# A change to a kernel

A Trainium2 kernel in raw Bass. Each change is traced through the code before it is run; then its result is given, and at the end why.

## The inputs

From the reference program:

~~~python
D_MODEL = 1024
BATCH = 1
SEQ = 512
DEPTH = 1
HG_HEADS = 8
HG_DK = 128
HG_DV = 128
HG_CHUNK = 64
RET_HEADS = 4
RET_DK = 256
RET_DV = 512
RET_CHUNK = 128
ROPE_BASE = 10000.0
PEER_HEADS = 8
PEER_NKEYS = 128
PEER_N_EXPERTS = PEER_NKEYS * PEER_NKEYS
PEER_QDIM = 256
PEER_HALF = PEER_QDIM // 2
PEER_TOPK = 16
PEER_BLOCK = 128
NORM_EPS = 1e-6
IN_SIZES = (HG_HEADS * HG_DK, HG_HEADS * HG_DK, HG_HEADS * HG_DV, HG_HEADS * HG_DV,
            RET_HEADS * RET_DK, RET_HEADS * RET_DK, RET_HEADS * RET_DV, RET_HEADS * RET_DV,
            D_MODEL, D_MODEL)
IN_WIDTH = (2 * HG_HEADS * HG_DK + 2 * HG_HEADS * HG_DV + 2 * RET_HEADS * RET_DK
            + 2 * RET_HEADS * RET_DV + 2 * D_MODEL)
CHUNK = 64
Q_BLOCK = 128
MIX = D_MODEL
W_LRU = MIX // 2
LRU_BLOCKS = 8
LRU_BW = W_LRU // LRU_BLOCKS
LRU_C = 8.0
CONV_A = 4
SB_HEADS = 4
SB_DH = MIX // 4 // SB_HEADS
SB_W = SB_HEADS * SB_DH
DF_HEADS = 4
DF_DV = MIX // 4 // DF_HEADS
DF_DQK = DF_DV // 2
CONV_FF = 3
def setup_inputs(seed=0):
    out = dict(first_inputs(seed))
    for name, value in second_inputs(seed + 1).items():
        if name != "x":
            out[name + "_2"] = value
    return out
def setup_inputs(seed=0):
    import zlib
    import numpy as np
    out = dict(_drawn_inputs(seed))
    spreads = {}
    factors = {'hg_norm_w': 3.133,
     'norm1_g_2': 3.236,
     'conv_a_b_2': 8.264,
     'b_rgate_2': 35.489,
     'b_igate_2': 33.208,
     'lam_k1_2': 8.0,
     'subln_g_2': 28.252,
     'norm2_g_2': 11.278,
     'conv_ff_b_2': 23.251,
     'final_g_2': 22.973}
    for name, (base, spread) in spreads.items():
        noise = np.random.default_rng([zlib.crc32(name.encode()), seed]).standard_normal(out[name].shape)
        drawn = base * np.exp(spread * noise) if base else spread * noise
        out[name] = __import__('jax').numpy.asarray(drawn.astype(out[name].dtype))
    for name, factor in factors.items():
        out[name] = (out[name] * factor).astype(out[name].dtype)
    return out
~~~

## The kernel

This version passes the check below. Parts that the changes do not touch are left out, as marked.

~~~python
import numpy as np
import concourse.bass as bass
from concourse import mybir
F32 = mybir.dt.float32
F32R = mybir.dt.float32r
U32 = mybir.dt.uint32
ACT = mybir.ActivationFunctionType
ALU = mybir.AluOpType
AX = mybir.AxisListType
P = 128
D = 1024
T = 512
KT = D // P
TT = T // P
EPS = 1e-6
HG_HEADS, HG_DK = 8, 128
RET_HEADS, RET_DK, RET_DV = 4, 256, 512
PEER_HEADS, TOPK, NKEYS = 8, 16, 128
# ... lines 19 to 21 left out
GROUP = 32
LEAD_TILES, TURN_AT = 14, 12
LOT_TILES = (4, 4, 4, 4, 4, 4, 2, 2)
TOKENS_PER_BATCH = 4
HOTS = 4
STAGED_TOKENS = 64
LOTS = P // STAGED_TOKENS
# ... lines 29 to 35 left out
PLAIN_BANK = (0, 1, 5, 6, 0, 1)
# ... lines 37 to 48 left out
TAB = {}
# ... lines 50 to 59 left out
RAW = 4
class Count:
    def __init__(self, eng, passed):
        self.eng, self.passed, self.base, self.loops = eng, passed, {}, []
    def alone(self):
        if self.loops:
            self.eng.sem_inc(self.passed, 1)
    def due(self, sem, n=1, back=0):
        self.base[sem.name] = self.base.get(sem.name, 0) + n
        value = least = self.base[sem.name] - back
        for reg, deltas, first in self.loops:
            step = deltas.get(sem.name, 0)
            if step:
                value = value + reg * step
                least += step * first
        assert least >= 0 or isinstance(value, int), sem.name
        return max(value, 0) if isinstance(value, int) else value
    def once(self, body, *args):
        before = dict(self.base)
        body(*args)
        self.delta = {s: v - before.get(s, 0) for s, v in self.base.items() if v != before.get(s, 0)}
    def loop(self, first, end, body):
        start, delta = dict(self.base), self.delta
        self.alone()
        self.base = {s: v - first * delta.get(s, 0) for s, v in start.items()}
        with self.eng.Fori(first, end) as i:
            self.loops.append((i, delta, first))
            body(i)
            self.loops.pop()
        self.base = {s: v + (end - first) * delta.get(s, 0) for s, v in start.items()}
    def repeat(self, n, body):
        self.once(body, 0)
        if n > 1:
            self.loop(1, n, body)
def build(nc, x, weights, vectors, tables, keys, lru_gates, out):
    top = nc.sbuf_base + (-nc.sbuf_base) % 64
    limit = nc.sbuf_usable_end
    def place(name, shape, at, dtype=F32):
        size = int(np.prod(shape[1:])) * 4
        assert top + at + size <= limit, (name, top + at + size, limit)
        return nc.alloc_sbuf_tensor_at(name, shape, dtype, offset=top + at)
    KB = 1024
    w_raw = place("w_raw", [P, RAW, 1024], 0)
    w_hi = place("w_hi", [P, 2, 1024], 16 * KB, F32R)
    w_lo = place("w_lo", [P, 2, 1024], 24 * KB, F32R)
    h_hi = place("h_hi", [P, KT, T], 32 * KB, F32R)
    h_lo = place("h_lo", [P, KT, T], 48 * KB, F32R)
    X0 = 64 * KB
    resid = place("resid", [P, KT, T], X0)
    SMALL = 80 * KB
    rstd = place("rstd", [P, T], SMALL)
    sq = place("sq", [P, 2, T], SMALL + 2 * KB)
    tmp = place("tmp", [P, 2, T], SMALL + 6 * KB)
# ... lines 113 to 120 left out
    A0 = TAB0 + 4 * TAB["cos"][0]
# ... lines 122 to 126 left out
    hq_ = place("hg_q_then_o", [P, HG_HEADS, T], A0)
# ... lines 128 to 131 left out
    hv = place("hg_v", [P, TT, HG_HEADS * 128], X0)
    W0 = A0 + 80 * KB
    att = place("hg_att", [P, TT * 640], W0)
    head_k = [place(f"head_k{p}", [P, T], W0 + (10 + 2 * p) * KB) for p in range(2)]
    head_v = [place(f"head_v{p}", [P, TT, 128], W0 + (14 + 2 * p) * KB) for p in range(2)]
    far_k = place("far_k", [P, 3, 128], W0 + 18 * KB)
    far_q = place("far_q", [P, 768], W0 + 20 * KB)
    masks = place("masks", [P, len(LEVELS), P], W0 + 23 * KB)
    skip = place("skip", [P, 1], W0 + 27 * KB)
    scan_keep = place("scan_keep", [P, T], W0 + 16 * KB)
    far_e = place("far_e", [P, 3, 128], W0 + 28 * KB)
    lev_e, lev_z = tmp, sq
    rv = place("ret_v_then_o", [P, TT, RET_HEADS * RET_DV], A0 + 48 * KB)
    rot_q = place("rot_q", [P, 2, T], W0)
    rot_k = place("rot_k", [P, 2, T], W0 + 4 * KB)
    ratt = place("ret_att", [P, TT * 512], W0 + 8 * KB)
    cos_sin = place("cos_sin", [P, 2, T], W0 + 16 * KB)
# ... lines 149 to 162 stand in the diff
    hot1 = place("hot1", [P, HOTS, TOKENS_PER_BATCH, NKEYS], A0 + 56 * KB)
    peer_q = place("peer_q", [P, 16, T], A0 + 64 * KB)
    stage = place("gate_stage", [P, NKEYS, STAGED_TOKENS], A0 + 64 * KB)
    cand = place("cand", [P, PEER_HEADS, CANDS], SMALL + 2 * KB)
    place_f = place("place_f", [P, 4, CHOICES], SMALL + 6 * KB)
    low_f = place("low_f", [P, CHOICES], SMALL + 8 * KB)
    pick = place("pick", [P, CHOICES, TOPK], SMALL + 2 * KB)
    S1 = A0 + 96 * KB
# ... lines 171 to 209 left out
    bank = [nc.alloc_psum_tensor(f"bank{n}", [P, T], F32) for n in range(8)]
    gates = nc.dram_tensor("gates", (T // STAGED_TOKENS, NKEYS, NKEYS, STAGED_TOKENS), F32, kind="Internal").ap()
    acts = nc.dram_tensor("acts", (NKEYS, P, T), F32, kind="Internal").ap()
    def sem(name):
        return nc.alloc_semaphore(name)
# ... lines 215 to 221 left out
    consts_in, tab_in, masks_in, cs_in, keys_in, lru_in = (sem(n) for n in (
        "consts_in", "tab_in", "masks_in", "cs_in", "keys_in", "lru_in"))
    x_again = [sem(f"x_again{n}") for n in range(4)]
    distance_in, gates_out, out_done = (sem(n) for n in (
        "distance_in", "gates_out", "out_done"))
    hi_split, split_done, hot_gated = (sem(n) for n in (
        "hi_split", "split_done", "hot_gated"))
    choices_here, hot_distance, last_hot = (sem(n) for n in ("choices_here", "hot_distance", "last_hot"))
    tile_done, sq_used, lev_done, far_done, o_done = (sem(n) for n in (
        "tile_done", "sq_used", "lev_done", "far_done", "o_done"))
    ret_s_done, ret_o_done, score_done, turned, batch_done, lru_gate_done = (sem(n) for n in (
        "ret_s_done", "ret_o_done", "score_done", "turned", "batch_done", "lru_gate_done"))
    sb_z_done, sb_tail_done, sb_o_done, df_s_done, df_pt_done, df_o_done = (sem(n) for n in (
        "sb_z_done", "sb_tail_done", "sb_o_done", "df_s_done", "df_pt_done", "df_o_done"))
    acc_read_act, acc_read_dve, tok_read = (sem(n) for n in (
        "acc_read_act", "acc_read_dve", "tok_read"))
    act_step, sq_done, root_done, bounds_exp, logf_done, head_ready = (sem(n) for n in (
        "act_step", "sq_done", "root_done", "bounds_exp", "logf_done", "head_ready"))
    far_q_exp, lev_exp, att_far, o_read, rvh_ready, ret_o_read = (sem(n) for n in (
        "far_q_exp", "lev_exp", "att_far", "o_read", "rvh_ready", "ret_o_read"))
    score_read, scores_copied, best_exp, gate_read, ew_hi_ready, lam_exp = (sem(n) for n in (
        "score_read", "scores_copied", "best_exp", "gate_read", "ew_hi_ready", "lam_exp"))
    lam_ready, lru_gate_read, lru_decays, lru_root, lru_gelu, sb_ln = (sem(n) for n in (
        "lam_ready", "lru_gate_read", "lru_decays", "lru_root", "lru_gelu", "sb_ln"))
    sb_exp, df_exp, df_pt_read, df_o_read = (sem(n) for n in (
        "sb_exp", "df_exp", "df_pt_read", "df_o_read"))
    dve_step, eps_set, ones_set, h_ready, bounds_shifted, f_done = (sem(n) for n in (
        "dve_step", "eps_set", "ones_set", "h_ready", "bounds_shifted", "f_done"))
    decay_done, far_e_ready, lev_diff, far_ready, lev_ready, lev_read = (sem(n) for n in (
        "decay_done", "far_e_ready", "lev_diff", "far_ready", "lev_ready", "lev_read"))
    halves_done, norm_scaled = sem("halves_done"), sem("norm_scaled")
    norm_hi = sem("norm_hi")
    gains_ready, gains_root, plain_hi, sq_staged, sq_added, sum_done = (sem(n) for n in (
# ... lines 255 to 260 stand in the diff
        "rot_ready", "ret_att", "normed", "gated", "chosen_done", "best_shifted"))
    hot_ready, weighted, ew_ready, x_added, resid_ready, lam_abs = (sem(n) for n in (
        "hot_ready", "weighted", "ew_ready", "x_added", "resid_ready", "lam_abs"))
    softplus_done, conv_done, lru_var, mixed_ready, sb_z_read, sb_sp_ready = (sem(n) for n in (
        "softplus_done", "conv_done", "lru_var", "mixed_ready", "sb_z_read", "sb_sp_ready"))
    sb_tail_read, sb_w_ready, sb_o_read, df_s_read, df_max, df_p_ready = (sem(n) for n in (
        "sb_tail_read", "sb_w_ready", "sb_o_read", "df_s_read", "df_max", "df_p_ready"))
    ff_silu, ff_ready, down_read, final_done = (sem(n) for n in (
        "ff_silu", "ff_ready", "down_read", "final_done"))
    START, at = {}, 0
    for name, n in STREAM:
        START[name] = at
# ... lines 273 to 279 stand in the diff
    def one(t, i):
        return t[:, bass.ds(i, 1), :].rearrange("p a n -> p (a n)")
    def score_bank(tt, n):
        return bank[2 + n] if tt % 2 else bank[(6 + n) % 8]
    def f32(t):
        return t.bitcast(F32)
# ... lines 286 to 288 left out
    def _(sp):
        c = Count(sp, sp_passed)
        sp.dma_start(vec[:], vectors).then_inc(consts_in, 16)
        def load(i, slot):
            sp.wait_ge(split_done, c.due(split_done, 1, back=RAW))
            sp.dma_start(w_raw[:, slot, :], weights[bass.ds(i, 1), :, :].rearrange("a p n -> (a p) n")).then_inc(raw_loaded[slot], 16)
        def load_run(first, n):
            def four(i):
                for s in range(RAW):
                    load(i * RAW + (first + s), s)
            c.repeat(n // RAW, four)
        def opening(i):
            for s in range(RAW):
                sp.dma_start(resid[:, 2 * s:2 * s + 2, :], x[:, 2 * s:2 * s + 2, :]).then_inc(x_part[s], 16)
                load(i * RAW + s, s)
        def four_tiles(i):
            for s in range(RAW):
                load(i * RAW + s, s)
        c.once(opening, 0)
# ... lines 308 to 314 stand in the diff
                    load(g * (2 * GROUP) + (i * RAW + (START["experts"] + s)), s)
            c.repeat(GROUP // RAW, four)
        c.repeat(NKEYS // GROUP, first_layer)
        def load_key(e, slot):
            sp.wait_ge(weighted, c.due(weighted, 1, back=KEY_SLOTS))
            sp.dma_start(act_in[:, slot, :], acts[bass.ds(e, 1), :, :].rearrange("a p n -> (a p) n")).then_inc(act_landed[slot], 16)
            sp.dma_start(g_in[:, slot, :].rearrange("p (b t) -> p b t", t=STAGED_TOKENS),
                         gates[:, :, bass.ds(e, 1), :].rearrange("b k a t -> k b (a t)")).then_inc(gate_in[slot], 16)
        sp.wait_ge(gates_out, c.due(gates_out, 16 * (T // STAGED_TOKENS)))
        for g in range(NKEYS // GROUP):
            for p in range(2):
                sp.wait_ge(act_spilled[p], c.due(act_spilled[p], 16 * GROUP // 2))
            first = START["experts"] + g * (2 * GROUP) + GROUP
# ... lines 328 to 343 left out
    def _(pool):
# ... lines 345 to 347 left out
        def split(slot):
            pair = slot % 2
# ... lines 350 to 359 left out
        def gate_batches(lot, i):
            for p in range(HOTS):
                pool.wait_ge(hot_ready, c.due(hot_ready, 2 if p < HOTS - 1 else 1))
                at = bass.ds((lot % LOTS) * STAGED_TOKENS + (i * HOTS + p) * TOKENS_PER_BATCH, TOKENS_PER_BATCH)
                gate = chosen_t[:, 2, at]
                nc.gpsimd.tensor_tensor(hot1[:, p], hot1[:, p], gate.unsqueeze(2).to_broadcast((P, TOKENS_PER_BATCH, NKEYS)),
                                        ALU.mult).then_inc(hot_gated, 1)
        tile = START["experts"]
# ... lines 368 to 384 left out
        tail = START["experts"] + NKEYS - tile
# ... lines 386 to 391 left out
    def _(pe):
        c = Count(pe, pe_passed)
        mm = nc.tensor.matmul
        def settle():
            pe.wait_ge(acc_read_act, c.due(acc_read_act, 0))
            pe.wait_ge(acc_read_dve, c.due(acc_read_dve, 0))
            pe.wait_ge(tok_read, c.due(tok_read, 0))
        def three(out_, hi, lo, rhs_hi, rhs_lo, first, last):
            mm(out_, hi, rhs_hi, start=first, stop=False)
            mm(out_, hi, rhs_lo, start=False, stop=False)
            return mm(out_, lo, rhs_hi, start=False, stop=last)
        def tile_fm(p, rhs_hi, rhs_lo, acc, first=True, last=True):
            pe.wait_ge(split_done, c.due(split_done))
            for k in range(KT):
                col = slice(k * P, (k + 1) * P)
                ins = three(acc, w_hi[:, p, col], w_lo[:, p, col], rhs_hi[:, k, :], rhs_lo[:, k, :],
                            first and k == 0, last and k == KT - 1)
            ins.then_inc(tile_done, 1)
        def tiles_fm(n, rhs_hi, rhs_lo, read):
            def two(i):
                for p in range(2):
                    pe.wait_ge(read, c.due(read, 1, back=2))
                    tile_fm(p, rhs_hi, rhs_lo, bank[p][:])
            c.repeat(n // 2, two)
        def dense_fm(n, rhs_hi, rhs_lo, read):
            settle()
            tiles_fm(n, rhs_hi, rhs_lo, read)
        def first_two(rhs_hi, rhs_lo, read, ready):
# ... lines 420 to 422 left out
            for k in range(KT):
                ready(k)
                col = slice(k * P, (k + 1) * P)
# ... lines 426 to 429 left out
        def first_plain(acc):
            pe.wait_ge(split_done, c.due(split_done))
            for k in range(KT):
                col = slice(k * P, (k + 1) * P)
# ... lines 434 to 440 left out
        def last_plain(p, acc):
            pe.wait_ge(split_done, c.due(split_done))
            for k in range(KT):
                col = slice(k * P, (k + 1) * P)
# ... lines 445 to 448 left out
        def first_normed(p, acc):
            pe.wait_ge(split_done, c.due(split_done))
            for k in range(KT):
                col = slice(k * P, (k + 1) * P)
# ... lines 453 to 455 left out
        def sum_up(slot=0, at=7):
            pe.wait_ge(sq_added, c.due(sq_added, KT))
            mm(bank[at][:], ones[:], sq[:, slot, :], start=True, stop=True).then_inc(sum_done, 1)
        def plain_fm(plain, sum_after):
            before = c.due(plain_read, plain) - plain
            for u in range(plain):
                acc = bank[PLAIN_BANK[u]][:]
                if u >= 4:
                    pe.wait_ge(plain_read, before + u - 3)
# ... lines 465 to 473 left out
        def fresh_fm(n, plain, sum_after, read, also_read=0, late_sum=None):
            before = plain_fm(plain, sum_after)
            c.due(read, also_read)
            if late_sum:
                pe.wait_ge(plain_read, before + 4)
                late_sum()
            for p in range(2):
                pe.wait_ge(plain_read, before + 1 + max(u for u in range(plain) if PLAIN_BANK[u] == p))
                if p == 0:
                    first_normed(p, bank[p][:])
                else:
                    tile_fm(p, h_hi, h_lo, bank[p][:])
            c.due(read, 2)
            pe.wait_ge(plain_read, before + plain)
            if n > plain + 2:
                tiles_fm(n - plain - 2, h_hi, h_lo, read)
# ... lines 490 to 496 stand in the diff
                pe.wait_ge(split_done, c.due(split_done))
                for k2 in range(2):
                    k = 2 * j + k2
# ... lines 500 to 522 stand in the diff
                pe.wait_ge(split_done, c.due(split_done))
            for k in (2 * part, 2 * part + 1):
                col = slice(k * P, (k + 1) * P)
                ins = three(acc, w_hi[:, p, col], w_lo[:, p, col], h_hi[:, k, :], h_lo[:, k, :], k == 0, k == KT - 1)
            if part == 3:
                ins.then_inc(tile_done, 1)
        def hgrn_head(i, p):
            def level(lhs, rhs, l):
                pe.wait_ge(lev_read, c.due(lev_read, 1, back=2))
                for j in range(TT):
                    tok = slice(j * P, j * P + P)
                    if l == 0:
                        ins = mm(bank[2][:, tok], lhs[:, tok], rhs[:, tok], start=j == 0, stop=j == TT - 1)
                    else:
                        w = LEVELS[l]
                        right = rhs[:, tok].rearrange("p (b n) -> p b n", n=2 * w)[:, :, w:2 * w]
                        ins = mm(bank[2 + l % 2][:, j * (P // 2):(j + 1) * (P // 2)], lhs[:, tok], right, start=j == 0, stop=j == TT - 1)
                ins.then_inc(lev_done, 1)
# ... lines 541 to 546 stand in the diff
            mm(bank[5][:, 256:384], far_k[:, 2, :], far_q[:, 640:768], start=False, stop=True).then_inc(far_done, 1)
            tile_part(0, bank[0][:], 0)
            for l in range(1, len(LEVELS)):
                pe.wait_ge(lev_ready, c.due(lev_ready, 2))
                level(lev_z[:, l % 2, :], lev_z[:, l % 2, :], l)
# ... lines 552 to 563 left out
        def values(g):
            def sums():
                for p in range(2):
                    pe.wait_ge(sq_done, c.due(sq_done))
                    mm(bank[6 + p][:], ones[:], sq[:, p, :], start=True, stop=True).then_inc(sq_used, 1)
# ... lines 569 to 571 left out
        def ret_head(i):
# ... lines 573 to 579 left out
            tiles_fm(2, h_hi, h_lo, acc_read_act)
# ... lines 581 to 587 left out
                ins.then_inc(ret_o_done, 1)
            for m in range(4):
                if m == 2:
                    tiles_fm(2, h_hi, h_lo, acc_read_act)
                pe.wait_ge(sq_done, c.due(sq_done))
# ... lines 593 to 610 stand in the diff
            if n:
                tile_fm(n % 2, m_hi, m_lo, bank[n % 2][:])
            else:
                pe.wait_ge(split_done, c.due(split_done))
                pe.wait_ge(merged, c.due(merged, 0, back=1))
                for k in range(KT):
                    if k == KT - 1:
                        pe.wait_ge(merged, c.due(merged, 0))
                    col = slice(k * P, (k + 1) * P)
                    ins = three(bank[0][:], w_hi[:, 0, col], w_lo[:, 0, col], m_hi[:, k, :], m_lo[:, k, :], k == 0, k == KT - 1)
                ins.then_inc(tile_done, 1)
        pe.wait_ge(acc_read_dve, c.due(acc_read_dve, 0, back=1))
        fresh_fm(16, 4, 0, acc_read_act)
        settle()
        pe.wait_ge(keys_in, c.due(keys_in, 16))
        for tt in range(TT):
# ... lines 627 to 631 left out
        pe.wait_ge(score_read, c.due(score_read, 0, back=4))
# ... lines 633 to 665 left out
        def second_layer(first, last):
            for q in range(2):
                for half in range(2):
                    pe.wait_ge(split_done, c.due(split_done))
                    for e in range(2):
                        if half == 0:
                            pe.wait_ge(ew_ready, c.due(ew_ready))
                        for m in range(4):
                            col = slice(e * 512 + m * P, e * 512 + m * P + P)
# ... lines 675 to 684 left out
        fresh_fm(8, 6, 2, acc_read_act, late_sum=lambda: sum_up(1, 6))
# ... lines 686 to 708 left out
        def sb_tails(h):
            pe.wait_ge(sb_sp_ready, c.due(sb_sp_ready, TT))
            for j in range(TT):
                pe.wait_ge(sb_tail_read, c.due(sb_tail_read, 1, back=2))
                acc = bank[j % 2]
# ... lines 714 to 785 left out
        pe.wait_ge(acc_read_dve, c.due(acc_read_dve, 0, back=1))
        before = plain_fm(4, 0)
# ... lines 788 to 801 left out
        def down(i, first, last):
            for p in range(2):
                pe.wait_ge(split_done, c.due(split_done))
                for n in range(KT):
                    col = slice(n * P, n * P + P)
# ... lines 807 to 816 left out
    def _(act):
        c = Count(act, act_passed)
        fn = nc.scalar.activation
        def fn_at(*args, **kw):
            c.alone()
            return fn(*args, **kw)
        def evac(n, where, func=ACT.Copy, scale=1.0, first=0):
            def two(i):
                for p in range(2):
                    act.wait_ge(tile_done, c.due(tile_done))
                    fn_at(one(where, i * 2 + (first + p)), bank[p][:], func, scale=scale).then_inc(acc_read_act, 1)
            c.repeat(n // 2, two)
        def evac_tm(groups, where):
            def group(g):
                act.wait_ge(tile_done, c.due(tile_done, 4))
                for tt in range(TT):
                    fn_at(where[:, tt, bass.ds(g * 512, 512)], bank[2 + tt][:], ACT.Copy).then_inc(tok_read, 1)
                    act.wait_ge(tok_read, c.due(tok_read))
            c.repeat(groups, group)
        def norm(each, at=7):
# ... lines 837 to 883 left out
        evac(4, hk, ACT.Sigmoid, first=4)
# ... lines 885 to 888 left out
        def head_copies(i, p):
            fn_at(head_k[p][:], one(hk, i), ACT.Copy).then_inc(head_ready, 1)
            fn_at(head_v[p][:], hv[:, :, bass.ds(i * 128, 128)], ACT.Copy).then_inc(head_ready, 1)
        def far_decays(i):
# ... lines 893 to 897 left out
            for n, (j, bias) in enumerate(((1, None), (2, total[1]), (3, skip[:]), (2, None), (3, total[2]), (3, None))):
                extra = {} if bias is None else {"bias": bias}
                fn_at(far_q[:, n * P:n * P + P], tile[j], ACT.Exp, **extra).then_inc(far_q_exp, 1)
        def hgrn_head(i, p, last=False):
            for l in range(1, len(LEVELS)):
                act.wait_ge(lev_diff, c.due(lev_diff, 2))
                fn(lev_e[:, l % 2, :], lev_e[:, l % 2, :], ACT.Exp).then_inc(lev_exp, 1)
                if l == 2:
                    act.wait_ge(far_done, c.due(far_done))
                    fn(att[:, 128:512], bank[4][:, 0:384], ACT.Copy).then_inc(att_far, 1)
                    fn(att[:, 768:1024], bank[5][:, 0:256], ACT.Copy).then_inc(att_far, 1)
                    fn(att[:, 1408:1536], bank[5][:, 256:384], ACT.Copy).then_inc(att_far, 1)
                if l == 4 and not last:
                    head_copies(i + 1, 1 - p)
                if l == 6:
                    act.wait_ge(tile_done, c.due(tile_done))
                    fn_at(one(rq, i), bank[0][:], ACT.Copy).then_inc(acc_read_act, 1)
            if not last:
                far_decays(i + 1)
            act.wait_ge(tile_done, c.due(tile_done))
            fn_at(one(rk, i), bank[1][:], ACT.Copy, scale=RET_DK ** -0.5).then_inc(acc_read_act, 1)
            act.wait_ge(o_done, c.due(o_done))
            fn_at(one(hq_, i), bank[6][:], ACT.Copy).then_inc(o_read, 1)
        def hgrn_heads(i, last=False):
            hgrn_head(i * 2, 0)
            hgrn_head(i * 2 + 1, 1, last)
# ... lines 924 to 932 stand in the diff
        act.dma_start(cos_sin[:], tables[:, TAB["cos"][0]:TAB["cos"][0] + 1024].rearrange("p (a n) -> p a n", a=2)).then_inc(cs_in, 16)
        act.dma_start(decay[:], tables[:, TAB["decay"][0]:TAB["decay"][0] + RET_HEADS * T].rearrange("p (a n) -> p a n", a=RET_HEADS)).then_inc(cs_in, 16)
        def values(g):
            for p in range(2):
                fn_at(sq[:, p, :], one(hq_, g * 2 + p), ACT.Square).then_inc(sq_done, 1)
            for p in range(2):
                act.wait_ge(sq_used, c.due(sq_used))
                act.wait_ge(normed, c.due(normed, 1, back=2))
                fn(tmp[:, p, :], bank[6 + p][:], ACT.Sqrt, scale=1.0 / 128, bias=eps[:]).then_inc(root_done, 1)
            act.wait_ge(tile_done, c.due(tile_done, 4))
            for tt in range(TT):
                fn_at(rv[:, tt, bass.ds(g * 512, 512)], bank[2 + tt][:], ACT.Copy).then_inc(tok_read, 1)
        c.repeat(RET_HEADS, values)
        def gate_tiles(i, where):
            for p in range(2):
                act.wait_ge(tile_done, c.due(tile_done))
                fn_at(one(where, i * 2 + p), bank[p][:], ACT.Sigmoid).then_inc(acc_read_act, 1)
        def ret_head(i):
            act.wait_ge(tok_read, RET_HEADS * TT + 2 * TT)
            act.wait_ge(ret_o_read, c.due(ret_o_read, 0))
            fn_at(rvh[:], rv[:, :, bass.ds(i * RET_DV, RET_DV)], ACT.Copy).then_inc(rvh_ready, 1)
# ... lines 954 to 957 left out
            for m in range(4):
                if m < 2:
                    act.wait_ge(ret_o_done, c.due(ret_o_done))
                    fn_at(rv[:, m, bass.ds(i * RET_DV, T)], bank[4 + m % 2][:], ACT.Copy).then_inc(ret_o_read, 1)
                    act.wait_ge(ret_o_read, c.due(ret_o_read))
                    fn_at(sq[:, m % 2, :], rv[:, m, bass.ds(i * RET_DV, T)], ACT.Square).then_inc(sq_done, 1)
                else:
                    act.wait_ge(ret_o_done, c.due(ret_o_done))
                    fn_at(rv[:, m, bass.ds(i * RET_DV, T)], bank[4 + m % 2][:], ACT.Copy).then_inc(ret_o_read, 1)
                    act.wait_ge(ret_o_read, c.due(ret_o_read))
            for m in range(2, 4):
                act.wait_ge(sq_used, c.due(sq_used))
                fn_at(sq[:, m % 2, :], rv[:, m, bass.ds(i * RET_DV, T)], ACT.Square).then_inc(sq_done, 1)
            gate_tiles(i, gb)
# ... lines 972 to 1001 stand in the diff
            act.wait_ge(acc_read_dve, c.due(acc_read_dve))
            plain_part(k, v("norm_ffn", k))
            squares(k)
        root(eps[:])
# ... lines 1006 to 1017 stand in the diff
                fn(scores[:, tt, n * 4:n * 4 + 4, :].rearrange("p a n -> p (a n)"), score_bank(tt, n)[:], ACT.Copy).then_inc(score_read, 1)
        def shares():
            act.wait_ge(best_shifted, c.due(best_shifted))
            fn(best_s[:], best_s[:], ACT.Exp).then_inc(best_exp, 1)
        def key_act(e, p):
            act.wait_ge(tile_done, c.due(tile_done))
            act.wait_ge(act_spilled[p], c.due(act_spilled[p], 16, back=16))
            fn(act_out_s[:, p, :], bank[p][:], ACT.Gelu_apprx_tanh).then_inc(acc_read_act, 1)
            act.wait_ge(acc_read_act, c.due(acc_read_act))
            act.dma_start(acts[bass.ds(e, 1), :, :].rearrange("a p n -> (a p) n"), act_out_s[:, p, :]).then_inc(act_spilled[p], 16)
        def key_acts(first, n):
            c.repeat(n // 2, lambda i: [key_act(i * 2 + (first + p), p) for p in range(2)])
        def gate_batches(lot, i):
            p = HOTS - 1
            first = (lot % LOTS) * STAGED_TOKENS + (i * HOTS + p) * TOKENS_PER_BATCH
            for t in range(TOKENS_PER_BATCH):
                fn_at(hot2[:, p, t, :], t_("iota128"), ACT.Abs, scale=-1.0,
                      bias=chosen_t[:, 1, bass.ds(first + t, 1)]).then_inc(hot_distance, 1)
            act.wait_ge(hot_distance, c.due(hot_distance, TOKENS_PER_BATCH))
            c.alone()
            fn_at(hot2[:, p], hot2[:, p], ACT.Relu, scale=-1.0, bias=ones[:, 0:1]).then_inc(last_hot, 1)
            for p in range(HOTS):
                act.wait_ge(batch_done, c.due(batch_done))
                t0 = (i * HOTS + p) * TOKENS_PER_BATCH
                fn_at(stage[:, :, bass.ds(t0, TOKENS_PER_BATCH)].rearrange("p k t -> p t k"),
                      bank[2 + p][:].rearrange("p (t k) -> p t k", k=NKEYS), ACT.Copy).then_inc(gate_read, 1)
        c.base[acc_read_act.name] = ACT_READ["experts"]
# ... lines 1045 to 1097 left out
        evac(2, in2, first=6)
# ... lines 1099 to 1218 left out
    def _(dve):
        c = Count(dve, dve_passed)
        ve = nc.vector
        tt_ = ve.tensor_tensor
        ts = ve.tensor_scalar
        stt = ve.scalar_tensor_tensor
        def pair(hi, lo, value, done):
            ve.tensor_copy(hi, value).then_inc(dve_step, 1)
            dve.wait_ge(dve_step, c.due(dve_step))
            tt_(lo, value, f32(hi), ALU.subtract).then_inc(done, 1)
            dve.wait_ge(done, c.due(done))
# ... lines 1230 to 1243 left out
        def normed_parts(gain, plain, where, between=None):
# ... lines 1245 to 1320 left out
        def diff(i, l):
# ... lines 1322 to 1324 left out
            last = left[:, :, w - 1:w].to_broadcast((P, T // (2 * w), w))
# ... lines 1326 to 1363 left out
        def hgrn_head(i, p, last=False):
# ... lines 1365 to 1375 left out
            if not last:
                far_start(i + 1)
            select(top)
            if not last:
                far_scaled(i + 1, 1 - p)
        def hgrn_heads(i, last=False):
            hgrn_head(i * 2, 0)
            hgrn_head(i * 2 + 1, 1, last)
        far_start(0)
        far_scaled(0, 0)
# ... lines 1386 to 1392 stand in the diff
            for n, (src, dst) in enumerate(((rq, rot_q), (rk, rot_k))):
                x1, x2 = one(src, i * 2), one(src, i * 2 + 1)
                for m, (f1, f2, op) in enumerate(((cos, sin, ALU.subtract), (sin, cos, ALU.add))):
                    tt_(rtmp[:, 0, :], x1, f1, ALU.mult).then_inc(dve_step, 1)
                    tt_(rtmp[:, 1, :], x2, f2, ALU.mult).then_inc(dve_step, 1)
# ... lines 1398 to 1401 left out
        def ret_head(i, last=False):
# ... lines 1403 to 1412 left out
            ve.reciprocal(tmp[:, 0, :], tmp[:, 0, :]).then_inc(dve_step, 1)
            dve.wait_ge(dve_step, c.due(dve_step))
            for m in range(4):
                o = rv[:, m, bass.ds(i * RET_DV, T)]
                done = normed if m == 3 else dve_step
                tt_(o, o, tmp[:, 0, :], ALU.mult).then_inc(done, 1)
            dve.wait_ge(dve_step, c.due(dve_step, 3))
            dve.wait_ge(normed, c.due(normed))
        def hg_norm(i):
            for p in range(2):
                n = i * 2 + p
                dve.wait_ge(root_done, c.due(root_done))
                ve.reciprocal(tmp[:, p, :], tmp[:, p, :]).then_inc(dve_step, 1)
                dve.wait_ge(dve_step, c.due(dve_step))
# ... lines 1427 to 1447 stand in the diff
                g = one(ga, i * 2 + p)
# ... lines 1449 to 1463 stand in the diff
                n = i * 2 + p
                dve.wait_ge(tile_done, c.due(tile_done, 2))
                tt_(bank[p][:], one(gb, n), bank[p][:], ALU.mult).then_inc(dve_step, 1)
                dve.wait_ge(dve_step, c.due(dve_step))
                tt_(bank[p][:], one(ga, n), bank[p][:], ALU.add).then_inc(merge_summed, 1)
                dve.wait_ge(merge_hi, c.due(merge_hi))
                c.alone()
                tt_(one(m_lo, n), bank[p][:], f32(one(m_hi, n)), ALU.subtract).then_inc(merged, 1)
                dve.wait_ge(merged, c.due(merged))
        c.repeat(4, merge)
        def to_residual(k):
            dve.wait_ge(tile_done, c.due(tile_done))
            tt_(resid[:, k, :], resid[:, k, :], bank[k % 2][:], ALU.add).then_inc(acc_read_dve, 1)
            dve.wait_ge(acc_read_dve, c.due(acc_read_dve))
        for k in range(KT):
            if k % 2 == 0:
                dve.wait_ge(x_again[k // 2], 16)
# ... lines 1481 to 1594 left out
        def one_hots(step):
            turned_keys = bank[6 + step // per_block % 2]
            for p in range(HOTS):
                dve.wait_ge(batch_done, c.due(batch_done, 1, back=HOTS))
                first = (step % per_block * HOTS + p) * TOKENS_PER_BATCH
# ... lines 1600 to 1621 left out
        for step in range(TT * per_block - 1):
            tt, part = step // per_block, step % per_block
# ... lines 1624 to 1651 left out
        c.base[tile_done.name] = START["in_2"] - 1
# ... lines 1653 to 1805 left out
        c.base[tile_done.name] = START["out_2"]
# ... lines 1807 to 1844 left out
def tables_of_shapes():
# ... lines 1846 to 1859 left out
    half = RET_DK // 2
# ... lines 1861 to 1875 left out
def kernel(**inputs):
# ... lines 1877 to 1889 left out
    at = np.cumsum([0, 1024, 1024, 1024, 1024, 1024, 1024, 2048, 2048, 1024, 1024])
    hq, hf, hi, hg, rq, rk, rv, rg, gate_a, gate_b = (w_in[:, at[n]:at[n + 1]] for n in range(10))
    w2 = a["w_in_2"][0]
    at = np.cumsum([0, 512, 512, 256, 256, 256, 256, 256, 256])
    xa, ya, sq, sk, sv, dq, dk, dv = (w2[:, at[n]:at[n + 1]] for n in range(8))
# ... lines 1895 to 1897 left out
    experts = np.concatenate([u_tiles, v_tiles], axis=1).reshape(-1, P, 1024)
# ... lines 1899 to 1901 left out
    rqk = np.stack([fm(rq), fm(rk)], axis=1).reshape(-1, P, 1024)
# ... lines 1903 to 1916 left out
        np.broadcast_to(lam_qk, (P, 128))], axis=1)
# ... lines 1918 to 1938 left out
~~~

## The check

Each version is built for the chip and then run in the instruction-level simulator with its race detector on. The run must end, and the outputs must be finite and agree with the reference within bounds. A version can fail by a data race, a semaphore race, a deadlock, NaN or inf, wrong values, a read of memory that it has not written, or a refusal by the build. The simulator fills memory that was never written with NaN and refuses most reads of bytes that still belong to an earlier tile.

## Change 1, to the kernel above

~~~diff
--- before.py
+++ after.py
@@ -149,14 +149,14 @@
     rtmp = place("ret_tmp", [P, 2, T], W0 + 20 * KB)
     rvh = place("ret_head_v", [P, TT, RET_DV], X0)
     decay = place("decay", [P, RET_HEADS, T], X0 + 8 * KB)
-    oh_hi = place("o_hg_hi", [P, 8, T], W0, F32R)
+    oh_hi = place("o_hg_hi", [P, 8, T], A0, F32R)
     oh_lo = place("o_hg_lo", [P, 8, T], X0, F32R)
     ga = place("gate_a", [P, 8, T], A0 + 16 * KB)
     gb = place("gate_b", [P, 8, T], A0 + 32 * KB)
-    or_hi = place("o_ret_hi", [P, 16, T], W0, F32R)
+    or_hi = place("o_ret_hi", [P, TT, RET_HEADS, T], A0 + 48 * KB, F32R)
+    or_lo = place("o_ret_lo", [P, 16, T], W0, F32R)
     m_hi = place("merged_hi", [P, 8, T], A0 + 16 * KB, F32R)
     m_lo = place("merged_lo", [P, 8, T], A0 + 32 * KB, F32R)
-    or_lo = [place("o_ret_lo0", [P, 8, T], X0, F32R), place("o_ret_lo1", [P, 8, T], A0, F32R)]
     act_out_s = place("act_out_stage", [P, 2, T], A0)
     scores = place("scores", [P, TT, 16, NKEYS], A0 + 24 * KB)
     sub_keys = place("sub_keys", [P, 16, NKEYS], A0 + 56 * KB)
@@ -255,6 +255,7 @@
         "gains_ready", "gains_root", "plain_hi", "sq_staged", "sq_added", "sum_done"))
     rstd_ready, rstd_spread, plain_read, part_free, merge_summed, merge_hi = (sem(n) for n in (
         "rstd_ready", "rstd_spread", "plain_read", "part_free", "merge_summed", "merge_hi"))
+    silu_done, gate_product, gate_hi = (sem(n) for n in ("silu_done", "gate_product", "gate_hi"))
     merged, bank_summed, conv_begun, ff_product, ff_hi_done, rstd_f_ready = (sem(n) for n in (
         "merged", "bank_summed", "conv_begun", "ff_product", "ff_hi_done", "rstd_f_ready"))
     rot_ready, ret_att, normed, gated, chosen_done, best_shifted = (sem(n) for n in (
@@ -273,7 +274,7 @@
         at += n
     START["end"] = at
     ACT_READ, at = {}, 0
-    for name, n in (("hf", 8), ("hq", 8), ("rqk", 16), ("gates", 16), ("hg", 8), ("rg", 16),
+    for name, n in (("hf", 8), ("hq", 8), ("rqk", 16), ("gates", 16),
                     ("peer_q", 12), ("experts", NKEYS), ("in_2", 6), ("late_2", 4)):
         ACT_READ[name] = at
         at += n
@@ -308,7 +309,9 @@
         sp.dma_start(tab[:], tables[:, 0:TAB["cos"][0]]).then_inc(tab_in, 16)
         sp.dma_start(masks[:].rearrange("p l n -> p (l n)"), tables[:, TAB["levels"][0]:TAB["levels"][0] + len(LEVELS) * P]).then_inc(masks_in, 16)
         sp.dma_start(scan_keep[:], tables[:, TAB["scan_keep"][0]:TAB["scan_keep"][0] + T]).then_inc(masks_in, 16)
-        c.loop(1, START["experts"] // RAW, four_tiles)
+        c.loop(1, START["w_hg"] // RAW, four_tiles)
+        for name, n in (("rg", 16), ("w_hg", 8), ("w_ret", 16), ("w_out", 8), ("peer_q", 16)):
+            load_run(START[name], n)
         def first_layer(g):
             def four(i):
                 for s in range(RAW):
@@ -490,7 +493,7 @@
         def square_sum(k, at=7):
             pe.wait_ge(sq_done, c.due(sq_done))
             mm(bank[at][:], ones[:], sq[:, k % 2, :], start=k == 0, stop=k == KT - 1).then_inc(sq_used, 1)
-        def group_tm(between=None):
+        def group_tm(between=None, at=2, fresh=False):
             for j in range(4):
                 if between and j == 2:
                     between()
@@ -500,23 +503,24 @@
                     col = slice(k2 * 512, k2 * 512 + 512)
                     for tt in range(TT):
                         tok = slice(tt * P, tt * P + P)
-                        o = bank[2 + tt][:]
-                        if k == 0:
+                        o = bank[(at + tt) % 8][:]
+                        if k == 0 and not fresh:
                             pe.wait_ge(tok_read, c.due(tok_read, 1, back=TT))
                         mm(o, h_hi[:, k, tok], w_hi[:, j % 2, col], start=k == 0, stop=False)
                         mm(o, h_hi[:, k, tok], w_lo[:, j % 2, col], start=False, stop=False)
                         ins = mm(o, h_lo[:, k, tok], w_hi[:, j % 2, col], start=False, stop=k == KT - 1)
                 ins.then_inc(tile_done, 1)
-        def dense_tm(groups):
-            settle()
-            c.repeat(groups, lambda g: group_tm())
         def norm(at=7):
             for k in range(KT):
                 square_sum(k, at)
         pe.wait_ge(ones_set, c.due(ones_set))
         fresh_fm(16, 4, 1, acc_read_act, also_read=4)
-        dense_tm(2)
         settle()
+        group_tm()
+        group_tm(at=6, fresh=True)
+        c.due(tok_read, TT)
+        pe.wait_ge(acc_read_act, c.due(acc_read_act, 0))
+        pe.wait_ge(tok_read, TT)
         def tile_part(p, acc, part):
             if part == 0:
                 pe.wait_ge(acc_read_act, c.due(acc_read_act, 1, back=2))
@@ -541,6 +545,7 @@
             pe.wait_ge(head_ready, c.due(head_ready, 2))
             level(head_k[p], one(hq_, i), 0)
             pe.wait_ge(far_ready, c.due(far_ready))
+            pe.wait_ge(tok_read, 2 * TT)
             pe.wait_ge(att_far, c.due(att_far, 3, back=3))
             mm(bank[4][:, 0:384], far_k[:, 0, :], far_q[:, 0:384], start=True, stop=True)
             mm(bank[5][:, 0:256], far_k[:, 1, :], far_q[:, 384:640], start=True, stop=False)
@@ -593,18 +598,30 @@
                 mm(bank[6][:], ones[:], sq[:, m % 2, :], start=m == 0, stop=m == 3).then_inc(sq_used, 1)
         c.repeat(RET_HEADS, ret_head)
         pe.wait_ge(ret_o_read, c.due(ret_o_read, 0))
-        dense_fm(8, h_hi, h_lo, acc_read_act)
-        pe.wait_ge(gated, c.due(gated, 8))
-        dense_fm(8, oh_hi, oh_lo, acc_read_dve)
-        dense_fm(16, h_hi, h_lo, acc_read_act)
-        pe.wait_ge(gated, c.due(gated, 16))
-        settle()
+        dense_fm(24, h_hi, h_lo, gated)
+        for n in range(2):
+            pe.wait_ge(gated, c.due(gated, 0, back=1 - n))
+            tile_fm(n, oh_hi, oh_lo, bank[n][:])
+        c.due(acc_read_dve, 2)
+        tiles_fm(6, oh_hi, oh_lo, acc_read_dve)
+        def ret_tile(half, acc):
+            pe.wait_ge(split_done, c.due(split_done))
+            for k in range(KT):
+                col = slice(k * P, (k + 1) * P)
+                ins = three(acc, w_hi[:, half, col], w_lo[:, half, col], or_hi[:, k % TT, 2 * half + k // TT, :], or_lo[:, half * KT + k, :],
+                            half == 0 and k == 0, half == 1 and k == KT - 1)
+            ins.then_inc(tile_done, 1)
         def two_deep(i):
             for n in range(2):
                 pe.wait_ge(merged, c.due(merged, 1, back=2))
-                tile_fm(0, or_hi[:, 0:8, :], or_lo[0], bank[n][:], last=False)
-                tile_fm(1, or_hi[:, 8:16, :], or_lo[1], bank[n][:], first=False)
-        c.repeat(4, two_deep)
+                for half in range(2):
+                    ret_tile(half, bank[n][:])
+        for n in range(2):
+            pe.wait_ge(acc_read_dve, c.due(acc_read_dve, 0, back=1 - n))
+            c.due(merged, 1)
+            for half in range(2):
+                ret_tile(half, bank[n][:])
+        c.repeat(3, two_deep)
         settle()
         for n in range(KT):
             pe.wait_ge(acc_read_dve, c.due(acc_read_dve, 1, back=2))
@@ -924,9 +941,12 @@
         fn(head_k[0][:], hk[:, 0, :], ACT.Copy).then_inc(head_ready, 1)
         act.wait_ge(decay_done, c.due(decay_done, HG_HEADS))
         far_decays(0)
-        evac_tm(2, hv)
-        act.wait_ge(tok_read, 2 * TT)
+        evac_tm(1, hv)
         fn(head_v[0][:], hv[:, :, 0:128], ACT.Copy).then_inc(head_ready, 1)
+        act.wait_ge(tile_done, c.due(tile_done, 4))
+        for tt in range(TT):
+            fn(hv[:, tt, 512:1024], bank[(6 + tt) % 8][:], ACT.Copy).then_inc(tok_read, 1)
+        act.wait_ge(tok_read, c.due(tok_read, TT))
         c.once(hgrn_heads, 0)
         c.loop(1, HG_HEADS // 2 - 1, hgrn_heads)
         c.once(hgrn_heads, HG_HEADS // 2 - 1, True)
@@ -972,30 +992,31 @@
             act.wait_ge(sq_used, c.due(sq_used, 2))
             fn(tmp[:, 0, :], bank[6][:], ACT.Sqrt, scale=1.0 / RET_DV, bias=eps[:]).then_inc(root_done, 1)
         c.repeat(RET_HEADS, ret_head)
-        def silu(n):
-            def two(i):
-                for p in range(2):
-                    act.wait_ge(tile_done, c.due(tile_done))
-                    act.wait_ge(gated, c.due(gated, 1, back=2))
-                    fn(sq[:, p, :], bank[p][:], ACT.Silu).then_inc(acc_read_act, 1)
-            c.repeat(n // 2, two)
-        silu(8)
+        def gate(p, hi):
+            act.wait_ge(tile_done, c.due(tile_done))
+            fn(bank[p][:], bank[p][:], ACT.Silu).then_inc(silu_done, 1)
+            act.wait_ge(gate_product, c.due(gate_product))
+            fn_at(hi, bank[p][:], ACT.Copy).then_inc(gate_hi, 1)
+        def hg_gate(i):
+            for p in range(2):
+                gate(p, one(oh_hi, i * 2 + p))
+        def ret_gate(h):
+            for m in range(4):
+                gate(m % 2, or_hi[:, m, bass.ds(h, 1), :].rearrange("p a n -> p (a n)"))
+        c.repeat(4, hg_gate)
+        c.repeat(RET_HEADS, ret_gate)
         act.wait_ge(tile_done, c.due(tile_done, 8))
-        silu(16)
-        act.wait_ge(gated, c.due(gated, 0))
-        act.dma_start(sub_keys[:], keys).then_inc(keys_in, 16)
+        for n in range(4):
+            act.dma_start(resid[:, 2 * n:2 * n + 2, :], x[:, 2 * n:2 * n + 2, :]).then_inc(x_again[n], 16)
         def merge(i):
             for p in range(2):
                 n = i * 2 + p
                 act.wait_ge(merge_summed, c.due(merge_summed))
                 fn_at(one(m_hi, n), bank[p][:], ACT.Copy).then_inc(merge_hi, 1)
-        c.once(merge, 0)
-        c.loop(1, 3, merge)
-        act.wait_ge(tile_done, c.due(tile_done, 15))
-        for n in range(4):
-            act.dma_start(resid[:, 2 * n:2 * n + 2, :], x[:, 2 * n:2 * n + 2, :]).then_inc(x_again[n], 16)
-        c.once(merge, 3)
-        c.due(tile_done, 1 + KT)
+        c.repeat(4, merge)
+        act.wait_ge(tile_done, c.due(tile_done, 16))
+        act.dma_start(sub_keys[:], keys).then_inc(keys_in, 16)
+        c.due(tile_done, KT)
         c.due(acc_read_dve, 8)
         root_table()
         for k in range(KT):
@@ -1006,12 +1027,13 @@
         norm_parts(4)
         act.wait_ge(lam_abs, c.due(lam_abs))
         fn(tiny[:, 0:4], tiny[:, 4:8], ACT.Exp).then_inc(lam_exp, 1)
+        c.due(plain_read, 4)
+        evac(4, peer_q, first=4)
         act.wait_ge(lam_exp, c.due(lam_exp))
         act.wait_ge(softplus_done, c.due(softplus_done))
         fn(tiny[:, 58:60], tiny[:, 56:58], ACT.Exp).then_inc(lam_ready, 1)
         act.wait_ge(lam_ready, c.due(lam_ready))
-        c.due(plain_read, 4)
-        evac(12, peer_q, first=4)
+        evac(8, peer_q, first=8)
         for tt in range(TT):
             act.wait_ge(score_done, c.due(score_done))
             for n in range(4):
@@ -1386,7 +1408,6 @@
         c.once(hgrn_heads, 0)
         c.loop(1, HG_HEADS // 2 - 1, hgrn_heads)
         c.once(hgrn_heads, HG_HEADS // 2 - 1, True)
-        dve.wait_ge(cs_in, c.due(cs_in, 32))
         def turned_by_position(i):
             dve.wait_ge(ret_s_done, c.due(ret_s_done, 0))
             cos, sin = cos_sin[:, 0, :], cos_sin[:, 1, :]
@@ -1427,21 +1448,31 @@
                 gain = vec[:, bass.ds(n + VEC["hg_norm"][0], 1)]
                 stt(one(hq_, n), one(hq_, n), gain, tmp[:, p, :], ALU.mult, ALU.mult).then_inc(normed, 1)
                 dve.wait_ge(normed, c.due(normed))
-        c.repeat(HG_HEADS // 2, hg_norm)
+        c.once(hg_norm, 0)
+        dve.wait_ge(cs_in, c.due(cs_in, 32))
         turned_by_position(0)
+        c.loop(1, HG_HEADS // 2, hg_norm)
         c.once(ret_head, 0)
         c.loop(1, RET_HEADS - 1, ret_head)
         c.once(ret_head, RET_HEADS - 1, True)
-        c.base[acc_read_act.name] = ACT_READ["hg"]
+        def gate(p, o, hi, lo):
+            dve.wait_ge(silu_done, c.due(silu_done))
+            c.alone()
+            tt_(bank[p][:], o, bank[p][:], ALU.mult).then_inc(gate_product, 1)
+            dve.wait_ge(gate_hi, c.due(gate_hi))
+            c.alone()
+            tt_(lo, bank[p][:], f32(hi), ALU.subtract).then_inc(gated, 1)
+            dve.wait_ge(gated, c.due(gated))
         def hg_gate(i):
             for p in range(2):
                 n = i * 2 + p
-                dve.wait_ge(acc_read_act, c.due(acc_read_act))
-                tt_(tmp[:, p, :], one(hq_, n), sq[:, p, :], ALU.mult).then_inc(dve_step, 1)
-                dve.wait_ge(dve_step, c.due(dve_step))
-                pair(one(oh_hi, n), one(oh_lo, n), tmp[:, p, :], gated)
+                gate(p, one(hq_, n), one(oh_hi, n), one(oh_lo, n))
+        def ret_gate(h):
+            for m in range(4):
+                gate(m % 2, rv[:, m, bass.ds(h * RET_DV, T)], or_hi[:, m, bass.ds(h, 1), :].rearrange("p a n -> p (a n)"), one(or_lo, h * 4 + m))
         c.repeat(4, hg_gate)
-        c.base[tile_done.name] = START["w_hg"]
+        c.repeat(RET_HEADS, ret_gate)
+        c.base[tile_done.name] = START["w_hg"] + 16
         def branch_hg(i):
             for p in range(2):
                 dve.wait_ge(tile_done, c.due(tile_done))
@@ -1449,15 +1480,6 @@
                 tt_(g, g, bank[p][:], ALU.mult).then_inc(acc_read_dve, 1)
                 dve.wait_ge(acc_read_dve, c.due(acc_read_dve))
         c.repeat(4, branch_hg)
-        for half in range(2):
-            def ret_gate(i):
-                for m in range(4):
-                    dve.wait_ge(acc_read_act, c.due(acc_read_act))
-                    o = rv[:, m, bass.ds((i + half * 2) * RET_DV, T)]
-                    tt_(tmp[:, m % 2, :], o, sq[:, m % 2, :], ALU.mult).then_inc(dve_step, 1)
-                    dve.wait_ge(dve_step, c.due(dve_step))
-                    pair(one(or_hi, (i + half * 2) * 4 + m), one(or_lo[half], i * 4 + m), tmp[:, m % 2, :], gated)
-            c.repeat(2, ret_gate)
         c.base[tile_done.name] = START["w_ret"]
         def merge(i):
             for p in range(2):
~~~

### Trace

1. Hunks in order.
   - `oh_hi` moves to `A0`. `or_hi` becomes `[P, TT, RET_HEADS, T]` at `A0 + 48 KB`. `or_lo` becomes one buffer at `W0`.
   - Semaphores `silu_done`, `gate_product`, `gate_hi` are new. `ACT_READ` loses `hg` and `rg`.
   - sp loads `rg` before `w_hg`.
   - `group_tm` gains `at` and `fresh`; the second hi group uses banks 6, 7, 0, 1. `hgrn_head` gains a `tok_read` wait.
   - pe runs 24 gate tiles, 8 `w_hg` tiles, then `ret_tile`.
   - act splits the hv evacuation, uses `gate`, moves the x and key DMAs, and splits the peer evacuation.
   - dve moves the `cs_in` wait and `turned_by_position(0)`, and uses the new `gate`.

2. Aliases. `hq_` is 8*512*4 = 16 KB at `A0`, and `oh_hi[n]` covers exactly `hq_[n]`. `rv[:, m, h*512:+512]` and `or_hi[:, m, h, :]` are the same bytes, because T = RET_DV = 512. Can hi be written before its source is read? dve reads `o` in the product that increments `gate_product`, and act writes `hi` only after `wait_ge(gate_product)`. dve then reads `f32(hi)` after `gate_hi`. Each tile touches only its own bytes. Closed.

3. `or_lo` takes W0..W0+32 KB, the old place of `or_hi`. Rotation, `ratt` and `cos_sin` data lived there. The first `or_lo` write follows `silu_done`, which follows a `tile_done` that PE raises after all retention matmuls. The Trainium skill's TensorE page states that matmuls complete in program order. dve's own readers precede. `oh_lo` stays at X0, after `rvh` and `decay`.

4. Gate handshake on banks 0 and 1. For tile 0, PE waits `gated` >= max(1-2, 0) = 0. act writes silu in the bank, dve multiplies, act copies to hi, dve subtracts and increments `gated`. Tile 2 waits `gated` >= 1, tile 3 waits 2, tile 23 waits 22. Is any bank shared by two engines at once? Each access waits for the other engine's completion, as the PSUM page's bank rule demands. Each dve instruction has one PSUM input and one SBUF input, which is legal; PSUM writes are fp32. act starts tile n+1 only after `gate_product` n, which dve gives without needing tile n+1, so there is no cycle.

5. Next tiles. `w_hg` tile 0 waits `gated` >= 23 and tile 1 waits 24, so banks 0 and 1 are free; all `oh` tiles ended at 8. With B as the `acc_read_dve` base, two are counted, then `tiles_fm(6)` starts at B+3-2 = B+1: the read of tile 0. The last waits B+6. Return tiles wait B+7 for bank 0 and B+8 for bank 1. `merged` is counted to 2, then `two_deep` waits 1, 2, ..., 6. The total is 8, agreeing with the later back=1 value of 7.

6. `ret_tile` index: half 1, k 5 reads `or_hi[:, 1, 3, :]`, head 3 and m 1, and `or_lo[13]` = 3*4+1. It matches `h * 4 + m`. The bank starts at half 0, k 0, and stops at half 1, k 7. Weight slots are 0 then 1, matching load order.

7. Streams and counts. sp loops to `START["w_hg"]`, then loads 16 `rg`, 8 `w_hg`, 16 `w_ret`, 8 `w_out`, 16 `peer_q`. `repeat` recomputes the delta for each run. Slots stay 0..3, since all runs divide by 4. `branch_hg` starts at `START["w_hg"] + 16`, which is the new order; its end is `START["w_ret"]` if the layout is hg, w_hg, rg, w_ret. `STREAM` itself is left out, but the old dve bases agree with that layout. `ACT_READ`: hf+hq+rqk+gates = 48, and PE adds 12 for peer, so experts = 60 on both sides. Does dve later use a continuing `acc_read_act` base? Those lines are left out, so no fault is shown.

8. Second hi group. After `settle()`, banks 0 and 1 are read. Bank 7 held the square sum, and bank 6 a plain tile; `fresh_fm` waits `plain_read` for all four plain tiles. The bank 7 sum had to be consumed before the normalised tiles PE has already made. PE writes 6, 7, 0, 1 while act reads 2..5: different banks.

9. After that, `tok_read` has base 8. PE waits `tok_read` >= 4 before level 0 writes bank 2, so banks 2..5 are evacuated. Banks 4 and 5 follow too. Bank 0, in `tile_part(0, ...)`, and bank 6 come after `wait_ge(tok_read, 2 * TT)`. act copies `bank[(6 + tt) % 8]` to columns 512:1024 in the same tt order. Could PE's wait for `head_ready` block act? act needs only the second group, already issued before it. `head_v[0]` reads columns 0:128 after `evac_tm(1)` has waited for every copy. Later heads read hv after act's `tok_read` wait. The later literal `RET_HEADS * TT + 2 * TT` still holds.

10. dve order: `once(hg_norm, 0)`, `cs_in` wait, rotation 0, `loop(1, 4, hg_norm)`. Can rotation write `rot_q` at W0 while `att` is read there? `hg_norm(0)` waited `root_done`, which act raises after the last head's `o_done` and after its rq and rk copies. Does the loop's `self.delta` survive? The printed body of `turned_by_position` is a plain Python loop with no `once`; part is left out. rq and rk must lie clear of `rv`, since later rotations already ran after all of `rv` was written. The act `values` loop waits `normed` and is only delayed.

11. act DMAs. x goes to `resid` (X0) after `tile_done` counts 24+8: `oh_lo` has been read. `sub_keys`, at A0+56 KB inside `or_hi`, loads after 16 more, when `w_ret` is complete. Then `c.due(tile_done, KT)` gives the old total 8+16+8. Closed.

12. Peer evacuation. Tiles 4..7 go first, then `lam_ready`, then 8..15. Might dve need `lam_ready` before it frees a plain tile, stalling PE and so act? `lam_exp` is still issued before the evacuation, so softplus can proceed. The placement of dve's `lam_ready` wait is left out; no printed line shows a cycle.

13. Forecast: a pass. The riskiest new access is the second hi group into banks 6, 7, 0, 1 beside the first head, closed by `pe.wait_ge(tok_read, 2 * TT)`. The in-place gate is closed by `gate_product` and `gate_hi`. The remaining doubt lies in the unseen dve lines around `lam_ready` and the `acc_read_act` base.

Verdict before the run: it passes the check (chance of passing: 80 in 100).

### Result

The version passed the check. It also gave the right result on a Trainium2 chip.

## Why change 1 passed

A near version deadlocked:

~~~text
DeadlockException: Deadlock detected!
simulate(): machine quiescent with 8 timeline(s) still parked — deadlock:
  Core 0: ACT waits for PE, PE waits for ACT.
  The program has branches, so an instruction said to be still to come may never run.
  Core 0: ACT is stuck at I-11318 (EventSemaphore, just before kernel.py:962): sq_used (Sem143) is 0 and must be >= 1. PE I-3607 (Matmult, kernel.py:574) would add 1, but comes 49 instructions after I-3553, where PE is stuck; 21 more instructions would add to it.
[cut]
~~~

From that version to this one:

~~~diff
--- before.py
+++ after.py
@@ -518,5 +518,4 @@
         settle()
         group_tm()
-        c.due(tok_read, TT)
         group_tm(at=6, fresh=True)
         c.due(tok_read, TT)
~~~

The place most easily broken is the count of `tok_read` on the tensor queue. `group_tm()` keeps `fresh=False`, so at `k == 0` it calls `c.due(tok_read, 1, back=TT)` once per bank and adds 4 itself. `group_tm(at=6, fresh=True)` skips that call, and the single `c.due(tok_read, TT)` after it adds the other 4. The base is 8. The scalar queue gives 8: `evac_tm(1, hv)` four, the four copies from `bank[(6 + tt) % 8]` the rest. The first group of `values` then waits for 8 + 1 - 4 = 5 up to 8, all reached.

The near version has a second `c.due(tok_read, TT)`, so the base is 12 and the same waits ask for 9 to 12. The ninth increment is the first copy into `rv` in `values`, which stands behind `act.wait_ge(sq_used, ...)`. The message shows ACT stuck there, `sq_used` 0, and the tensor queue stuck at I-3553, 49 instructions before the I-3607 that would add 1. That fits a group whose sums come `between` its parts. The PE wait is cut from the message, so `tok_read` is not named there; but the one line that differs changes nothing except the tensor queue's `tok_read` base.

The rule comes from the code: the value that a wait takes from `due` must not exceed the increments that can be issued while it waits.

The trace in hindsight. Step 9 decided it with "`tok_read` has base 8", the number the near version breaks. It did not show that the first group adds its own 4 or follow the base to the waits of `values`, which come to 5 up to 8. Steps 7, 10 and 12 left doubts on unprinted lines: the later `acc_read_act` base, the clearance of rq and rk from `rv`, and the `lam_ready` wait. The pass shows that no fault the check detects came from them. The chip result was right too. Step 7 also inferred the `STREAM` order from the old bases.

To carry over. When a wait that also advances a hand-kept count is made optional for one call, add up the count per call against the other engine's increments, and carry the base to the next wait that uses it.
